# A change to a kernel

A Trainium2 kernel in Tile. Each change is traced through the code before it is run; then its result is given, and at the end why.

## The inputs

From the reference program:

~~~python
D_MODEL = 2048
BATCH = 1
SEQ = 256
DEPTH = 2
HGRN_DK = 128
HGRN_DV = 128
HGRN_HEADS = D_MODEL // (2 * HGRN_DV)
GDN_DK = 128
GDN_DV = 128
GDN_HEADS = D_MODEL // (2 * GDN_DV)
CONV_W = 4
CHUNK = 64
HGRN_KW = HGRN_HEADS * HGRN_DK
HGRN_VW = HGRN_HEADS * HGRN_DV
GDN_KW = GDN_HEADS * GDN_DK
GDN_VW = GDN_HEADS * GDN_DV
MIX_W = HGRN_VW + GDN_VW
IN_SPLITS = (HGRN_KW, HGRN_KW, HGRN_VW, HGRN_VW, GDN_KW, GDN_KW, GDN_VW, GDN_HEADS, GDN_HEADS, GDN_VW)
IN_W = sum(IN_SPLITS)
SB_HEADS = 16
SB_DH = D_MODEL // SB_HEADS
Q_BLOCK = 128
D_FF = 4 * D_MODEL
EPS = 1e-6
N_A_LAYERS = (DEPTH + 1) // 2
N_C_LAYERS = DEPTH // 2
kernel_name = "hgrn2_gdn_stickbreaking_hybrid"
_drawn_inputs = setup_inputs
def setup_inputs(seed: int = 0) -> dict:
    key = jax.random.key(seed)
    ks = jax.random.split(key, 20)
    def dense(k, shape, fan_in):
        return jax.random.normal(k, shape, jnp.float32) * (fan_in ** -0.5)
    def gain(k, shape):
        return 1.0 + 0.02 * jax.random.normal(k, shape, jnp.float32)
    dt = jnp.exp(jax.random.uniform(ks[5], (N_A_LAYERS, GDN_HEADS), jnp.float32,
                                    minval=float(np.log(1e-3)), maxval=float(np.log(1e-1))))
    return {
        "x": jax.random.normal(ks[0], (BATCH, SEQ, D_MODEL), jnp.float32),
        "mix_norm": gain(ks[1], (DEPTH, D_MODEL)),
        "a_w_in": dense(ks[2], (N_A_LAYERS, D_MODEL, IN_W), D_MODEL),
        "a_conv_w": dense(ks[3], (N_A_LAYERS, CONV_W, 2 * GDN_KW + GDN_VW), CONV_W),
        "a_a_log": jnp.log(jax.random.uniform(ks[4], (N_A_LAYERS, GDN_HEADS), jnp.float32,
                                              minval=1.0, maxval=16.0)),
        "a_dt_bias": dt + jnp.log(-jnp.expm1(-dt)),
        "a_lb_logits": 0.1 * jax.random.normal(ks[6], (N_A_LAYERS + 1, HGRN_KW), jnp.float32),
        "a_hgrn_norm": gain(ks[7], (N_A_LAYERS, HGRN_DV)),
        "a_gdn_norm": gain(ks[8], (N_A_LAYERS, GDN_DV)),
        "a_w_out": dense(ks[9], (N_A_LAYERS, MIX_W, D_MODEL), MIX_W),
        "c_w_qkv": dense(ks[10], (N_C_LAYERS, D_MODEL, 3 * SB_HEADS * SB_DH), D_MODEL),
        "c_w_o": dense(ks[11], (N_C_LAYERS, SB_HEADS * SB_DH, D_MODEL), SB_HEADS * SB_DH),
        "mlp_norm": gain(ks[12], (DEPTH, D_MODEL)),
        "mlp_w1": dense(ks[13], (DEPTH, D_MODEL, D_FF), D_MODEL),
        "mlp_w2": dense(ks[14], (DEPTH, D_FF, D_MODEL), D_FF),
        "final_norm": gain(ks[15], (D_MODEL,)),
    }
def setup_inputs(seed=0):
    import zlib
    import numpy as np
    out = dict(_drawn_inputs(seed))
    spreads = {}
    factors = {'mix_norm': 2.675,
     'a_lb_logits': 8.0,
     'a_hgrn_norm': 22.601,
     'a_gdn_norm': 22.859,
     'final_norm': 7.595,
     'mlp_norm': 8.0}
    for name, (base, spread) in spreads.items():
        noise = np.random.default_rng([zlib.crc32(name.encode()), seed]).standard_normal(out[name].shape)
        drawn = base * np.exp(spread * noise) if base else spread * noise
        out[name] = __import__('jax').numpy.asarray(drawn.astype(out[name].dtype))
    for name, factor in factors.items():
        out[name] = (out[name] * factor).astype(out[name].dtype)
    return out
~~~

## The kernel

This version passes the check below.

~~~python
from contextlib import ExitStack
import numpy as np
import concourse.bass as bass
import concourse.tile as tile
from concourse import mybir
from concourse._compat import with_exitstack
F32 = mybir.dt.float32
F32R = mybir.dt.float32r
U32 = mybir.dt.uint32
AF = mybir.ActivationFunctionType
ALU = mybir.AluOpType
PSUM = bass.MemoryType.PSUM
P = 128
T = 256
D = 2048
KT = D // P
KB = 8
NH = 8
CH = 4
EPS = 1e-6
LEVELS = 7
AHEAD = 3
PAIRS = [(i, 2) for i in range(0, KT - 2, 2)] + [(KT - 2, 1), (KT - 1, 1)]
SLOT = 4
C_ID, C_GT, C_LE, C_NT, C_MASK = 0, 1, 2, 3, 4
N_CST = 4 + LEVELS
G_MIX0, G_MLP0, G_MIX1, G_MLP1, G_FIN = (16 * i for i in range(5))
G_CONV = 80
G_LB0 = G_CONV + 96
G_LB1 = G_LB0 + 8
G_HN = G_LB1 + 8
G_GN = G_HN + 1
G_AL = G_GN + 1
G_DT = G_AL + 1
N_PRM = G_DT + 1
N_GDN = 3 * NH
N_HGR = 3 * NH
N_GATE = 2 * NH
@with_exitstack
def trunk_kernel(ctx, tc, xT, w_in, w_ab, w_out, w_qkv, w_o, w1, w2, prm_d, cst_d, outT):
    nc = tc.nc
    V, S, G, PE = nc.vector, nc.scalar, nc.gpsimd, nc.tensor
    S.preload_act_table_set("natural_log_exp_and_others")
    ctx.enter_context(tc.manual_schedule(engines={PE.engine}))
    const = ctx.enter_context(tc.tile_pool(name="const", bufs=1))
    keep = ctx.enter_context(tc.tile_pool(name="keep", bufs=1))
    wp = ctx.enter_context(tc.tile_pool(name="wp", bufs=4))
    ps_m = ctx.enter_context(tc.tile_pool(name="ps_m", bufs=3, space=PSUM))
    ps_x = ctx.enter_context(tc.tile_pool(name="ps_x", bufs=5, space=PSUM))
    small = ctx.enter_context(tc.tile_pool(name="small", bufs=2))
    def mm(out, lhsT, rhs, start=True, stop=True):
        return PE.matmul(out, lhsT, rhs, start=start, stop=stop)
    prm = const.tile([P, N_PRM], F32, name="prm")
    nc.scalar.dma_start(prm[:], prm_d)
    X = keep.tile([P, KT, T], F32, tag="X", name="x_in")
    def load_x(a, b):
        nc.sync.dma_start(X[:, a:b, :], xT[a:b].rearrange("k p t -> p k t"))
    load_x(0, 2)
    cst = const.tile([P, N_CST, P], F32, name="cst")
    ident, gt_m, le_m, nt_m = (cst[:, i, :] for i in range(4))
    ones_d = const.tile([P, P], F32, name="ones_d")
    G.memset(ones_d[:], 1.0 / D)
    ones_h = const.tile([P, P], F32, name="ones_h")
    G.memset(ones_h[:], 1.0 / P)
    ones = const.tile([P, P], F32, name="ones")
    G.memset(ones[:], 1.0)
    nones = const.tile([P, P], F32, name="nones")
    G.memset(nones[:], -1.0)
    reset = const.tile([P, T], F32, name="reset")
    G.memset(reset[:], 1.0)
    for i in range(4):
        G.memset(reset[:, 64 * i : 64 * i + 1], 0.0)
    eps = const.tile([P, 1], F32, name="eps")
    G.memset(eps[:], EPS)
    one = const.tile([P, 1], F32, name="one")
    G.memset(one[:], 1.0)
    stream = []
    def unit(u):
        for b in range(KT // KB):
            stream.append(u[b])
    for i in range(3):
        unit(w_in[i])
    unit(w_ab)
    for i in range(3, N_GDN + N_HGR + N_GATE):
        unit(w_in[i])
    for i in range(KT):
        unit(w_out[i])
    def mlp_units(layer):
        for c in range(CH):
            for j in range(KT):
                unit(w1[layer, c, j])
            for j in range(KT):
                unit(w2[layer, c, j])
    mlp_units(0)
    for i in range(48):
        unit(w_qkv[i])
    for i in range(KT):
        unit(w_o[i])
    mlp_units(1)
    ready = []
    state = {"split": 0, "used": 0}
    def pool_lo(n):
        n -= 2 * (N_GDN + 1)
        if n < -38:
            return V
        if n < 10:
            return G
        n -= 2 * (N_HGR + N_GATE)
        return G if -60 <= n < 2 and n % 2 == 0 else V
    def split_weights(src, eng):
        cols = src.shape[1] // KB
        raw = wp.tile([P, KB, P], F32, tag="raw", name="raw")[:, :, :cols]
        nc.sync.dma_start(raw[:], src.rearrange("p (k c) -> p k c", k=KB))
        hi = wp.tile([P, KB, P], F32R, tag="hi", name="whi")[:, :, :cols]
        S.copy(hi[:], raw[:])
        lo = wp.tile([P, KB, P], F32R, tag="lo", name="wlo")[:, :, :cols]
        eng.tensor_tensor(out=lo[:], in0=raw[:], in1=hi[:].bitcast(F32), op=ALU.subtract)
        return hi, lo
    def prefetch(upto):
        while state["split"] < min(len(stream), upto):
            n = state["split"]
            ready.append(split_weights(stream[n], pool_lo(n)))
            state["split"] += 1
    def next_weights():
        prefetch(state["used"] + AHEAD + 1)
        state["used"] += 1
        return ready.pop(0)
    chains = []
    def chain(gen):
        chains.append([1, gen])
    def tick():
        for c in list(chains):
            c[0] -= 1
            if c[0] <= 0:
                try:
                    c[0] = next(c[1])
                except StopIteration:
                    chains.remove(c)
    def drain(ok=lambda: not chains):
        while not ok():
            tick()
    def project(a, m=P):
        act, have = a
        ps = pm("pm")[:m]
        for b in range(KT // KB):
            hi, lo = next_weights()
            for j in range(KB):
                k = b * KB + j
                drain(lambda: k in have)
                mm(ps, hi[:, j, :], act[:, k, :, :], k == 0, False)
                mm(ps[:, 1, :], lo[:, j, :], act[:, k, 0, :], False, k == KT - 1)
                if j % SLOT == SLOT - 1:
                    tick()
        return ps
    def total(dst, ps, m=P):
        S.copy(dst, ps[:, 1, :])
        V.tensor_tensor(out=dst, in0=dst, in1=ps[:, 0, :], op=ALU.add)
    def pm(name):
        return ps_m.tile([P, 2, T], F32, tag="pm", name=name)
    def px(name):
        return ps_x.tile([P, 512], F32, tag="px", name=name)
    def new_h():
        return keep.tile([P, KT, 2, T], F32R, tag="h", name="h"), set()
    def new_o():
        return keep.tile([P, KT, 2, T], F32R, tag="o", name="o"), set()
    def halves(o, at, n, src):
        hi, lo = (o[0][:, at : at + n, i, :] for i in range(2))
        S.copy(hi, src)
        V.tensor_tensor(out=lo, in0=src, in1=hi.bitcast(F32), op=ALU.subtract)
        o[1].update(range(at, at + n))
    def normed(j, h, gain):
        act, have = h
        g = prm[:, gain + j : gain + j + 1]
        S.mul(act[:, j, 0, :], X[:, j, :], g)
        V.scalar_tensor_tensor(out=act[:, j, 1, :], in0=X[:, j, :], scalar=g, in1=act[:, j, 0, :].bitcast(F32),
                               op0=ALU.mult, op1=ALU.subtract)
        have.add(j)
    def squares(j, acc, eng):
        sq = small.tile([P, T], F32, tag="sq", name="sq")
        S.activation(sq[:], X[:, j, :], AF.Square)
        if j == 0:
            eng.tensor_copy(acc[:], sq[:])
        else:
            eng.tensor_tensor(out=acc[:], in0=acc[:], in1=sq[:], op=ALU.add)
    class Scale:
        def __init__(self, eng, col=False):
            self.eng, self.acc = eng, small.tile([P, T], F32, tag="acc", name="acc", bufs=1)
            self.want_col, self.ready = col, False
        def finish(self, wait=1):
            self.row = small.tile([P, T], F32, tag="R", name="R", bufs=2)
            if self.want_col:
                self.col = small.tile([P, 2], F32, tag="rcol", name="rcol", bufs=1)
            yield wait
            ps = px("ps_rms")
            mm(ps[:, :T], ones_d[:], self.acc[:])
            v = small.tile([P, T], F32, tag="rms_v", name="rms_v", bufs=1)
            S.activation(v[:], ps[:, :T], AF.Identity, bias=eps[:])
            y = small.tile([P, T], F32, tag="rms_y", name="rms_y", bufs=1)
            S.activation(y[:], v[:], AF.Ln)
            S.activation(y[:], y[:], AF.Exp, scale=-0.5)
            a = small.tile([P, T], F32, tag="rms_a", name="rms_a", bufs=1)
            V.tensor_tensor(out=a[:], in0=y[:], in1=y[:], op=ALU.mult)
            V.scalar_tensor_tensor(out=a[:], in0=v[:], scalar=-0.5, in1=a[:], op0=ALU.mult, op1=ALU.mult)
            V.scalar_tensor_tensor(out=self.row[:], in0=a[:], scalar=1.5, in1=y[:], op0=ALU.add, op1=ALU.mult)
            self.ready = True
            if self.want_col:
                yield 3
                ps = px("ps_rcol")
                for i in range(2):
                    PE.transpose(ps[:, i * P : (i + 1) * P], self.row[:, i * P : (i + 1) * P], ident)
                V.tensor_copy(self.col[:], ps[:, : 2 * P].rearrange("p (i c) -> p i c", i=2)[:, :, 0])
        def wait(self):
            drain(lambda: self.ready)
            return self.row
    def times(R, n):
        return R[:, None, :].to_broadcast([P, n, T])
    def log_sigmoid(out, x, t):
        S.activation(t, x, AF.Abs)
        S.activation(t, t, AF.Exp, scale=-1.0)
        S.activation(t, t, AF.Ln, bias=one[: t.shape[0]])
        V.scalar_tensor_tensor(out=out, in0=x, scalar=0.0, in1=t, op0=ALU.min, op1=ALU.subtract)
    h = new_h()
    scale = Scale(V)
    normed(0, h, G_MIX0)
    normed(1, h, G_MIX0)
    prefetch(1)
    for a, b in ((2, 5), (5, 8)):
        load_x(a, b)
        for j in range(a, b):
            normed(j, h, G_MIX0)
    prefetch(2)
    for a, b in ((8, 12), (12, 16)):
        load_x(a, b)
        for j in range(a, b):
            normed(j, h, G_MIX0)
    prefetch(4)
    nc.sync.dma_start(cst[:], cst_d)
    for j in range(KT):
        sq = small.tile([P, T], F32, tag="sq", name="sq")
        G.tensor_tensor(out=sq[:], in0=X[:, j, :], in1=X[:, j, :], op=ALU.mult)
        if j == 0:
            G.tensor_copy(scale.acc[:], sq[:])
        else:
            G.tensor_tensor(out=scale.acc[:], in0=scale.acc[:], in1=sq[:], op=ALU.add)
    chain(scale.finish(10))
    lb = const.tile([P, NH], F32, name="lb")
    oml = const.tile([P, NH], F32, name="oml")
    lbt = const.tile([P, 3, NH], F32, name="lbt")
    def lower_bounds():
        l0, l1 = prm[:, G_LB0 : G_LB0 + NH], prm[:, G_LB1 : G_LB1 + NH]
        V.tensor_tensor(out=lbt[:, 2, :], in0=l0, in1=l1, op=ALU.max)
        V.tensor_tensor(out=lbt[:, 0, :], in0=l0, in1=lbt[:, 2, :], op=ALU.subtract)
        V.tensor_tensor(out=lbt[:, 1, :], in0=l1, in1=lbt[:, 2, :], op=ALU.subtract)
        S.activation(lbt[:, 0:2, :], lbt[:, 0:2, :], AF.Exp)
        V.tensor_tensor(out=lbt[:, 2, :], in0=lbt[:, 0, :], in1=lbt[:, 1, :], op=ALU.add)
        V.reciprocal(lbt[:, 2, :], lbt[:, 2, :])
        V.tensor_tensor(out=lb[:], in0=lbt[:, 0, :], in1=lbt[:, 2, :], op=ALU.mult)
        V.tensor_scalar(out=oml[:], in0=lb[:], scalar1=-1.0, scalar2=1.0, op0=ALU.mult, op1=ALU.add)
    AB = 40
    with tc.tile_pool(name="mix", bufs=2) as mix:
        on = None
        heads_done = set()
        decays_ready = []
        def big(tag):
            return mix.tile([P, 3, T + 3], F32, tag=tag, name=tag, bufs=1 if tag == "c" else 2)
        def flat(tag):
            return mix.tile([P, T], F32, tag=tag, name=tag)
        def pair(tag):
            return mix.tile([P, 2, P], F32, tag=tag, name=tag)
        gtok = mix.tile([P, 2, AB], F32, name="gtok", bufs=1)
        nbeta = mix.tile([P, 2, NH], F32, name="nbeta", bufs=1)
        dec0 = mix.tile([P, NH], F32, name="dec0", bufs=1)
        nega = mix.tile([NH, 1], F32, name="nega", bufs=1)
        def decays(pab, R):
            ab, abt, gb = (big(n)[:AB, 0, :T] for n in "zcy")
            total(ab, pab)
            V.tensor_tensor(out=ab[:], in0=ab, in1=R[:AB, :], op=ALU.mult)
            V.tensor_scalar(out=ab[0:8, :], in0=ab[0:8, :], scalar1=prm[0:8, G_DT : G_DT + 1], scalar2=None, op0=ALU.add)
            S.activation(nega[:], prm[0:8, G_AL : G_AL + 1], AF.Exp)
            log_sigmoid(gb[:], ab[:], abt[:])
            S.activation(gb[32:AB, :], gb[32:AB, :], AF.Exp)
            V.scalar_tensor_tensor(out=gb[0:8, :], in0=ab[0:8, :], scalar=0.0, in1=abt[0:8, :], op0=ALU.max, op1=ALU.add)
            V.tensor_scalar(out=gb[0:8, :], in0=gb[0:8, :], scalar1=nega[:], scalar2=-1.0, op0=ALU.mult, op1=ALU.mult)
            yield 4
            pgt = px("pgt")
            for i in range(2):
                PE.transpose(pgt[:, i * 64 : i * 64 + AB], gb[:, i * P : (i + 1) * P], ident[:AB, :AB])
            V.tensor_copy(gtok[:], pgt[:, :128].rearrange("p (i c) -> p i c", i=2)[:, :, :AB])
            V.tensor_scalar(out=nbeta[:], in0=gtok[:, :, 32:AB], scalar1=-1.0, scalar2=None, op0=ALU.mult)
            yield 1
            pdec = px("pdec")
            mm(pdec[:, 0:8], gt_m, gtok[:, 0, 0:8])
            S.activation(dec0[:], pdec[:, 0:8], AF.Exp)
            decays_ready.append(True)
        def head_norm(po, w, dst):
            sq = mix.tile([P, T], F32, tag="hn_sq", name="hn_sq")
            S.activation(sq[:], po, AF.Square)
            yield 1
            ps = px("ps_hn")
            mm(ps[:, :T], ones_h[:], sq[:])
            S.activation(sq[:], ps[:, :T], AF.Ln, bias=eps[:])
            S.activation(sq[:], sq[:], AF.Exp, scale=-0.5)
            V.scalar_tensor_tensor(out=dst, in0=po, scalar=w, in1=sq[:], op0=ALU.mult, op1=ALU.mult)
        def halfwise(a, hs):
            return a[:].rearrange("p i (n m) -> p (i n) m", m=2 * hs)
        def gdn_head(hd, z, R):
            G.memset(z[:, :, 0:3], 0.0)
            V.tensor_tensor(out=z[:, :, 3:], in0=z[:, :, 3:], in1=times(R, 3), op=ALU.mult)
            c = big("c")[:, :, :T]
            for i in range(3):
                w = G_CONV + 4 * (8 * i + hd)
                S.mul(c[:, i, :], z[:, i, 0:T], prm[:, w : w + 1])
                for j in range(1, 4):
                    V.scalar_tensor_tensor(out=c[:, i, :], in0=z[:, i, j : j + T], scalar=prm[:, w + j : w + j + 1],
                                           in1=c[:, i, :], op0=ALU.mult, op1=ALU.add)
                yield 1
            y = big("y")[:, :, :T]
            log_sigmoid(y[:], c[:], y[:])
            S.activation(y[:], y[:], AF.Exp)
            V.tensor_tensor(out=y[:], in0=y[:], in1=c[:], op=ALU.mult)
            sq = c[:, 0:2, :]
            S.activation(sq[:], y[:, 0:2, :], AF.Square)
            yield 4
            ps = px("ps_l2")
            mm(ps[:].rearrange("p (a t) -> p a t", a=2), ones[:], sq)
            rs = z[:, 0:2, :T]
            S.activation(rs[:], ps[:].rearrange("p (a t) -> p a t", a=2), AF.Ln, bias=eps[:])
            S.activation(rs[:], rs[:], AF.Exp, scale=-0.5)
            qk = mix.tile([P, 2, T], F32, tag="qk", name="qk")
            V.scalar_tensor_tensor(out=qk[:, 0, :], in0=y[:, 0, :], scalar=float(P) ** -0.5, in1=rs[:, 0, :],
                                   op0=ALU.mult, op1=ALU.mult)
            V.tensor_tensor(out=qk[:, 1, :], in0=y[:, 1, :], in1=rs[:, 1, :], op=ALU.mult)
            while not decays_ready:
                yield 1
            gh = pair("gh")
            for i in range(2):
                S.mul(gh[:, i, :], le_m, gtok[:, i, hd : hd + 1])
            Y = pair("Y")
            S.copy(Y[:], cst[:, C_ID, None, :].to_broadcast([P, 2, P]))
            yield 2
            pd = px("ps_d")
            mm(pd[:, : 2 * P], gt_m, gh[:].rearrange("p i t -> p (i t)"))
            mm(pd[:, 2 * P : 3 * P], ones[:], gh[:, 1, :])
            E = mix.tile([P, 3, P], F32, tag="E", name="E")
            S.activation(E[:], pd[:, : 3 * P].rearrange("p (i t) -> p i t", i=3), AF.Exp)
            Em = pair("Em")
            G.affine_select(out=Em[:], in_=E[:, 0:2, :], pattern=[[0, 2], [1, P]], base=0, channel_multiplier=-1,
                            compare_op=ALU.is_ge, fill=0.0)
            yield 1
            pk = px("ps_kk")
            for i in range(2):
                mm(pk[:, i * 2 * P : (i + 1) * 2 * P].rearrange("p (a t) -> p a t", a=2),
                   qk[:, 1, i * P : (i + 1) * P], qk[:, :, i * P : (i + 1) * P])
            pk4 = pk[:].rearrange("p (i a t) -> p i a t", i=2, a=2)
            MT = pair("MT")
            for i in range(2):
                V.scalar_tensor_tensor(out=MT[:, i, :], in0=pk4[:, i, 1, :], scalar=nbeta[:, i, hd : hd + 1],
                                       in1=E[:, i, :], op0=ALU.mult, op1=ALU.mult)
            V.copy_predicated(halfwise(Y, 1)[:, :, 1:], mask(0), halfwise(MT, 1)[:, :, 1:])
            Xi = pair("Xi")
            V.transpose(Xi[:].rearrange("p i t -> p (i t)"), Y[:].rearrange("p i t -> p (i t)"))
            qkT = pair("qkT")
            V.tensor_tensor(out=qkT[:], in0=pk4[:, :, 0, :], in1=Em[:], op=ALU.mult)
            yield 1
            pt = px("ps_tr")
            for i in range(2):
                PE.transpose(pt[:, i * P : (i + 1) * P], y[:, 2, i * P : (i + 1) * P], ident)
            PE.transpose(pt[:, 2 * P : 3 * P], qk[:, 1, 0:P], ident)
            v = pair("v")
            S.copy(v[:], pt[:, : 2 * P].rearrange("p (i c) -> p i c", i=2))
            kd = mix.tile([P, P], F32, tag="kd", name="kd")
            S.mul(kd[:], pt[:, 2 * P : 3 * P], dec0[:, hd : hd + 1])
            qkd = pair("qkd")
            V.tensor_tensor(out=qkd[:], in0=qk[:, :, P:], in1=E[:, 2:3, :].to_broadcast([P, 2, P]), op=ALU.mult)
            yield 1
            for l in range(1, LEVELS):
                hs = 1 << l
                pu = px("ps_u")
                for i in range(2):
                    mm(pu[:, i * P : (i + 1) * P], MT[:, i, :], Xi[:, i, :])
                U = pair("U")
                S.copy(U[:], pu[:, : 2 * P].rearrange("p (i c) -> p i c", i=2))
                yield 1
                pz = px("ps_z")
                for i in range(2):
                    mm(pz[:, i * 64 : (i + 1) * 64].rearrange("p (n m) -> p n m", m=hs), U[:, i, :],
                       Y[:, i, :].rearrange("p (n m) -> p n m", m=2 * hs)[:, :, hs:])
                V.copy_predicated(halfwise(Y, hs)[:, :, hs:], mask(l), pz[:, :P].rearrange("p (n m) -> p n m", m=hs))
                if l < 5:
                    Xi = pair("Xi")
                    V.transpose(Xi[:].rearrange("p i t -> p (i t)"), Y[:].rearrange("p i t -> p (i t)"))
                elif l == 5:
                    for b in (0, 64):
                        V.transpose(Xi[b + 32 : b + 64, :, b : b + 32], Y[b : b + 32, :, b + 32 : b + 64])
                yield 1
            vn = pair("vn")
            pv = px("ps_vn")
            mm(pv[:, 0:P], Y[:, 0, :], v[:, 0, :])
            S.mul(vn[:, 0, :], pv[:, 0:P], gtok[:, 0, 32 + hd : 33 + hd])
            yield 1
            pS = px("ps_s")
            mm(pS[:, 0:P], kd[:], vn[:, 0, :])
            St = mix.tile([P, P], F32, tag="St", name="St")
            S.copy(St[:], pS[:, 0:P])
            yield 2
            pr = px("ps_r")
            mm(pr[:, 0:P], qkd[:, 1, :], St[:])
            V.tensor_tensor(out=v[:, 1, :], in0=v[:, 1, :], in1=pr[:, 0:P], op=ALU.subtract)
            yield 1
            pv1 = px("ps_vn1")
            mm(pv1[:, 0:P], Y[:, 1, :], v[:, 1, :])
            S.mul(vn[:, 1, :], pv1[:, 0:P], gtok[:, 1, 32 + hd : 33 + hd])
            yield 1
            po = px("ps_o")
            mm(po[:, 0:P], vn[:, 0, :], qkT[:, 0, :])
            mm(po[:, P:T], St[:], qkd[:, 0, :], True, False)
            mm(po[:, P:T], vn[:, 1, :], qkT[:, 1, :], False, True)
            yield from head_norm(po[:, :T], prm[:, G_GN : G_GN + 1], on[:, hd, :])
            heads_done.add(hd)
        def mask(l):
            return cst[:, C_MASK + l, :].rearrange("p (n m) -> p n m", m=1 << l).bitcast(U32)
        def hgrn_head(hd, z, R):
            z = z[:, :, 3:]
            V.tensor_tensor(out=z[:], in0=z[:], in1=times(R, 3), op=ALU.mult)
            c, y = big("c")[:, :, :T], big("y")[:, :, :T]
            ls, l = c[:, 0:2, :], y[:, 0:2, :]
            log_sigmoid(ls, z[:, 0:2, :], l)
            S.activation(ls[:], ls[:], AF.Exp)
            q = y[:, 2, :]
            V.tensor_tensor(out=q[:], in0=z[:, 0, :], in1=ls[:, 0, :], op=ALU.mult)
            lf = c[:, 2, :]
            S.activation(lf[:], ls[:, 1, :], AF.Ln, bias=lb[:, hd : hd + 1], scale=oml[:, hd : hd + 1])
            k = y[:, 0, :]
            V.scalar_tensor_tensor(out=k[:], in0=z[:, 1, :], scalar=0.0, in1=l[:, 1, :], op0=ALU.max, op1=ALU.add)
            S.activation(k[:], k[:], AF.Exp, scale=-1.0)
            S.mul(k[:], k[:], oml[:, hd : hd + 1])
            bc = flat("bc")
            V.tensor_tensor_scan(out=bc[:], data0=reset[:], data1=lf[:], initial=0.0, op0=ALU.mult, op1=ALU.add)
            t01 = mix.tile([P, 1], F32, tag="ht01", name="ht01")
            V.tensor_tensor(out=t01[:], in0=bc[:, 63:64], in1=bc[:, 127:128], op=ALU.add)
            yield 2
            pt = px("ps_htr")
            v = pair("v")
            for i in range(2):
                PE.transpose(pt[:, i * P : (i + 1) * P], z[:, 2, i * P : (i + 1) * P], ident)
            S.copy(v[:], pt[:, : 2 * P].rearrange("p (i c) -> p i c", i=2))
            yield 5
            att = mix.tile([P, 3, P], F32, tag="E", name="att")
            diag = att[:, 0:2, :]
            pdg = px("ps_dg")
            for i in range(2):
                mm(pdg[:, i * P : (i + 1) * P], k[:, i * P : (i + 1) * P], q[:, i * P : (i + 1) * P])
            V.tensor_tensor(out=diag, in0=pdg[:, :T].rearrange("p (i t) -> p i t", i=2),
                            in1=cst[:, C_ID, None, :].to_broadcast([P, 2, P]), op=ALU.mult)
            def level(l):
                hs = 1 << l
                E = flat("Y")
                if l < 6:
                    nb = T // (2 * hs)
                    b3 = bc[:].rearrange("p (n m) -> p n m", n=nb)
                    d = flat("hd")
                    G.tensor_tensor(out=d[:].rearrange("p (n m) -> p n m", n=nb), in0=b3,
                                    in1=b3[:, :, hs - 1 : hs].to_broadcast([P, nb, 2 * hs]), op=ALU.subtract)
                    d3, E3 = (a[:].rearrange("p (n m) -> p n m", n=nb) for a in (d, E))
                    S.activation(E3[:, :, :hs], d3[:, :, :hs], AF.Exp, scale=-1.0)
                    S.activation(E3[:, :, hs:], d3[:, :, hs:], AF.Exp)
                elif l == 6:
                    b3, E3 = (a[:].rearrange("p (n m) -> p n m", n=2) for a in (bc, E))
                    S.activation(E3[:, :, hs:], b3[:, :, hs:], AF.Exp)
                    for i in range(2):
                        S.activation(E3[:, i, :hs], b3[:, i, :hs], AF.Exp, scale=-1.0, bias=b3[:, i, 63:64])
                else:
                    S.activation(E[:, 0:64], bc[:, 0:64], AF.Exp, scale=-1.0, bias=t01[:])
                    S.activation(E[:, 64:128], bc[:, 64:128], AF.Exp, scale=-1.0, bias=bc[:, 127:128])
                    S.activation(E[:, 128:192], bc[:, 128:192], AF.Exp)
                    S.activation(E[:, 192:256], bc[:, 192:256], AF.Exp, bias=bc[:, 191:192])
                W = flat("W")
                nb = T // (2 * hs)
                q3, k3, E3, W3 = (a[:].rearrange("p (n m) -> p n m", n=nb) for a in (q, k, E, W))
                V.tensor_tensor(out=W3[:, :, hs:], in0=q3[:, :, hs:], in1=E3[:, :, hs:], op=ALU.mult)
                V.tensor_tensor(out=W3[:, :, :hs], in0=k3[:, :, :hs], in1=E3[:, :, :hs], op=ALU.mult)
                return W
            Ws = [level(0)]
            yield 2
            for l in range(LEVELS + 1):
                hs = 1 << l
                if l < LEVELS:
                    Ws.append(level(l + 1))
                W = Ws.pop(0)
                pa = px("ps_a")
                if l == LEVELS:
                    mm(pa[:, :P], W[:, :P], W[:, P:])
                    S.copy(att[:, 2, :], pa[:, :P])
                else:
                    for i in range(2):
                        mm(pa[:, i * 64 : (i + 1) * 64].rearrange("p (n m) -> p n m", m=hs), W[:, i * P : (i + 1) * P],
                           W[:, i * P : (i + 1) * P].rearrange("p (n m) -> p n m", m=2 * hs)[:, :, hs:])
                    V.copy_predicated(halfwise(diag, hs)[:, :, hs:], mask(l), pa[:, :P].rearrange("p (n m) -> p n m", m=hs))
                yield 1
            po = px("ps_ho")
            mm(po[:, :T].rearrange("p (i t) -> p i t", i=2), v[:, 0, :], att[:, 0:3:2, :], True, False)
            mm(po[:, P:T], v[:, 1, :], att[:, 1, :], False, True)
            yield from head_norm(po[:, :T], prm[:, G_HN : G_HN + 1], on[:, NH + hd, :])
            heads_done.add(NH + hd)
        def three():
            z = big("z")
            for i in range(3):
                total(z[:, i, 3:], project(h))
            return z
        def gate(o, at, z, n, R):
            V.tensor_tensor(out=z, in0=z, in1=times(R, n), op=ALU.mult)
            ls = big("y")[:, :n, :T]
            log_sigmoid(ls, z, ls)
            S.activation(ls, ls, AF.Exp)
            V.tensor_tensor(out=ls, in0=ls, in1=z, op=ALU.mult)
            while not set(range(at, at + n)) <= heads_done:
                yield 1
            V.tensor_tensor(out=ls, in0=ls, in1=on[:, at : at + n, :], op=ALU.mult)
            halves(o, at, n, ls)
        z = three()
        R = scale.wait()
        on = keep.tile([P, KT, T], F32, tag="X", name="on")
        chain(gdn_head(0, z, R))
        chain(decays(project(h, AB), R))
        lower_bounds()
        for hd in range(1, NH):
            chain(gdn_head(hd, three(), R))
        for hd in range(NH):
            chain(hgrn_head(hd, three(), R))
        o = new_o()
        for at, n in PAIRS:
            z = big("z")[:, :n, 3:]
            for i in range(n):
                total(z[:, i, :], project(h))
            chain(gate(o, at, z, n, R))
        drain()
    X = keep.tile([P, KT, T], F32, tag="X", name="x_res")
    for i in range(4):
        nc.gpsimd.dma_start(X[:, 4 * i : 4 * i + 4, :], xT[4 * i : 4 * i + 4].rearrange("k p t -> p k t"))
    def add_to_x(o, each=None):
        for i in range(KT):
            ps = project(o)
            for part in range(2):
                V.tensor_tensor(out=X[:, i, :], in0=X[:, i, :], in1=ps[:, part, :], op=ALU.add)
            if each is not None:
                each(i)
    def to_norm(o, gain, col=False):
        h, scale = new_h(), Scale(G, col)
        def each(j):
            normed(j, h, gain)
            squares(j, scale.acc, G)
        add_to_x(o, each)
        chain(scale.finish(4))
        return h, scale
    def mlp(h, scale, after):
        for c in range(CH):
            o = new_o()
            for at, n in PAIRS:
                t = small.tile([P, 2, T], F32, tag="relu", name="relu")[:, :n, :]
                for i in range(n):
                    total(t[:, i, :], project(h))
                V.scalar_tensor_tensor(out=t[:], in0=t[:], scalar=0.0, in1=times(scale.wait(), n), op0=ALU.max, op1=ALU.mult)
                S.activation(t[:], t[:], AF.Square)
                halves(o, at, n, t[:])
            if c < CH - 1:
                add_to_x(o)
        return after(o)
    h, scale = to_norm(o, G_MLP0)
    h, scale = mlp(h, scale, lambda o: to_norm(o, G_MIX1, True))
    with tc.tile_pool(name="sb", bufs=2) as sb:
        R2 = sb.tile([P, 2, T], F32, name="R2", bufs=1)
        atts = []
        N3 = 3 * P
        def strict(a):
            blocks = a[:].rearrange("p (i t) -> p i t", i=3)[:, 0:3:2, :]
            G.affine_select(out=blocks, in_=blocks, pattern=[[0, 2], [1, P]], base=0, channel_multiplier=-1,
                            compare_op=ALU.is_gt, fill=0.0)
        def weights_of_head(hd, qk):
            V.tensor_tensor(out=qk[:], in0=qk[:], in1=R2[:], op=ALU.mult)
            yield 2
            pz = px("ps_sz")
            mm(pz[:, :T], qk[:, 1, :P], qk[:, 0, :])
            mm(pz[:, T:N3], qk[:, 1, P:], qk[:, 0, P:])
            z = sb.tile([P, N3], F32, tag="sz", name="sz")
            S.copy(z[:], pz[:, :N3])
            l = sb.tile([P, N3], F32, tag="sl", name="sl")
            S.activation(l[:], z[:], AF.Abs)
            S.activation(l[:], l[:], AF.Exp, scale=-1.0)
            S.activation(l[:], l[:], AF.Ln, bias=one[:])
            V.scalar_tensor_tensor(out=l[:], in0=z[:], scalar=0.0, in1=l[:], op0=ALU.max, op1=ALU.add)
            strict(l)
            yield 5
            pc = px("ps_sc")
            mm(pc[:, :T], nt_m, l[:, :T], True, False)
            mm(pc[:, P:T], nones[:], l[:, T:], False, True)
            mm(pc[:, T:N3], nt_m, l[:, T:])
            V.tensor_tensor(out=z[:], in0=z[:], in1=pc[:, :N3], op=ALU.add)
            a = sb.tile([P, N3], F32, tag="satt", name="satt", bufs=16)
            S.activation(a[:], z[:], AF.Exp)
            strict(a)
            atts.append(a)
        def outputs(o, i, vT, rcol):
            vs = []
            yield 1
            for j in range(2):
                pt = px("ps_str")
                v = sb.tile([P, 2, P], F32, tag="sv", name="sv", bufs=3)
                for n in range(2):
                    PE.transpose(pt[:, n * P : (n + 1) * P], vT[:, j, n * P : (n + 1) * P], ident)
                for n in range(2):
                    S.mul(v[:, n, :], pt[:, n * P : (n + 1) * P], rcol[:, n : n + 1])
                vs.append(v)
            yield 1
            for j in range(2):
                hd, v = 2 * i + j, vs[j]
                drain(lambda: len(atts) > hd)
                a = atts[hd]
                po = px("ps_so")
                mm(po[:, :T], v[:, 0, :], a[:, :T], True, False)
                mm(po[:, P:T], v[:, 1, :], a[:, T:], False, True)
                halves(o, hd, 1, po[:, :T].rearrange("p (i t) -> p i t", i=1))
        for hd in range(16):
            qk = sb.tile([P, 2, T], F32, tag="sqk", name="sqk")
            for i in range(2):
                total(qk[:, i, :], project(h))
            if hd == 0:
                R = scale.wait()
                S.mul(R2[:, 0, :], R[:], float(P) ** -0.5)
                V.tensor_copy(R2[:, 1, :], R[:])
            chain(weights_of_head(hd, qk))
        o = new_o()
        for i in range(8):
            vT = sb.tile([P, 2, T], F32, tag="svT", name="svT")
            for j in range(2):
                total(vT[:, j, :], project(h))
            chain(outputs(o, i, vT, scale.col))
        h, scale = to_norm(o, G_MLP1)
    fin = []
    def last(o):
        scale = Scale(V)
        xg = keep.tile([P, KT, T], F32, tag="h", name="xg")
        def each(j):
            S.mul(xg[:, j, :], X[:, j, :], prm[:, G_FIN + j : G_FIN + j + 1])
            squares(j, scale.acc, V)
        add_to_x(o, each)
        chain(scale.finish(1))
        R = scale.wait()
        out = outT.rearrange("k p t -> p k t")
        for i, n, eng, q in ((11, 5, G, nc.gpsimd), (0, 4, V, nc.sync), (4, 4, V, nc.scalar), (8, 3, V, nc.sync)):
            y = xg[:, i : i + n, :]
            eng.tensor_tensor(out=y, in0=y, in1=R[:, None, :].to_broadcast([P, n, T]), op=ALU.mult)
            q.dma_start(out[:, i : i + n, :], y)
    mlp(h, scale, last)
def constants():
    c = np.zeros((P, N_CST, P), np.float32)
    r, s = np.arange(P)[:, None], np.arange(P)[None, :]
    c[:, C_ID] = r == s
    c[:, C_GT] = r > s
    c[:, C_LE] = r <= s
    c[:, C_NT] = -1.0 * (r >= s)
    for l in range(LEVELS):
        hs = 1 << l
        full = (r // (2 * hs) == s // (2 * hs)) & (r % (2 * hs) < hs) & (s % (2 * hs) >= hs)
        c[:, C_MASK + l] = np.tile(full.reshape(P, -1, 2 * hs)[:, :, hs:].reshape(P, 64), (1, 2))
    return c
def units(w):
    K, N = w.shape
    u = w.reshape(K // (KB * P), KB, P, N // P, P).transpose(3, 0, 2, 1, 4)
    return np.ascontiguousarray(u).reshape(N // P, K // (KB * P), P, KB * P)
def columns(v):
    return np.asarray(v).reshape(-1, P).T
def lay_out(i):
    w = i["a_w_in"][0]
    hq, hf, hi, hg, gq, gk, gv = (np.arange(1024) + 1024 * n for n in range(7))
    ga, gb, gg = np.arange(7168, 7176), np.arange(7176, 7184), np.arange(7184, 8208)
    order = []
    for hd in range(NH):
        s = slice(hd * P, (hd + 1) * P)
        order += [gq[s], gk[s], gv[s]]
    for hd in range(NH):
        s = slice(hd * P, (hd + 1) * P)
        order += [hq[s], hf[s], hi[s]]
    order += [gg, hg]
    arrays = {"w_in": units(w[:, np.concatenate(order)])}
    ab = np.zeros((D, 40), np.float32)
    ab[:, 0:8], ab[:, 32:40] = w[:, ga], w[:, gb]
    arrays["w_ab"] = np.ascontiguousarray(ab.reshape(KT // KB, KB, P, 40).transpose(0, 2, 1, 3)).reshape(KT // KB, P, KB * 40)
    arrays["w_out"] = units(np.roll(i["a_w_out"][0], 1024, axis=0))
    w = i["c_w_qkv"][0]
    order = []
    for hd in range(16):
        order += [np.arange(hd * P, (hd + 1) * P), np.arange(hd * P, (hd + 1) * P) + D]
    order.append(np.arange(2 * D, 3 * D))
    arrays["w_qkv"] = units(w[:, np.concatenate(order)])
    arrays["w_o"] = units(i["c_w_o"][0])
    arrays["w1"] = np.stack([units(a).reshape(CH, KT, KT // KB, P, KB * P) for a in i["mlp_w1"]])
    arrays["w2"] = np.stack([np.stack([units(b) for b in a.reshape(CH, D, D)]) for a in i["mlp_w2"]])
    prm = np.zeros((P, N_PRM), np.float32)
    for at, v in ((G_MIX0, i["mix_norm"][0]), (G_MLP0, i["mlp_norm"][0]), (G_MIX1, i["mix_norm"][1]),
                  (G_MLP1, i["mlp_norm"][1]), (G_FIN, i["final_norm"])):
        prm[:, at : at + KT] = columns(v)
    prm[:, G_CONV : G_CONV + 96] = i["a_conv_w"][0].T.reshape(24, P, 4).transpose(1, 0, 2).reshape(P, 96)
    prm[:, G_LB0 : G_LB0 + 8], prm[:, G_LB1 : G_LB1 + 8] = columns(i["a_lb_logits"][0]), columns(i["a_lb_logits"][1])
    prm[:, G_HN], prm[:, G_GN] = i["a_hgrn_norm"][0], i["a_gdn_norm"][0]
    prm[:8, G_AL], prm[:8, G_DT] = i["a_a_log"][0], i["a_dt_bias"][0]
    arrays["prm"] = prm
    arrays["cst"] = constants()
    arrays["xT"] = np.ascontiguousarray(i["x"][0].T).reshape(KT, P, T)
    return arrays
_ORDER = ["xT", "w_in", "w_ab", "w_out", "w_qkv", "w_o", "w1", "w2", "prm", "cst"]
def kernel(**inputs):
    import concourse.bacc as bacc
    from concourse.bass_utils import run_bass_kernel_spmd
    arrays = lay_out({k: np.asarray(v) for k, v in inputs.items()})
    nc = bacc.Bacc("TRN2", target_bir_lowering=False, num_devices=1)
    args = [nc.dram_tensor(f"in_{n}", arrays[n].shape, F32, kind="ExternalInput").ap() for n in _ORDER]
    out = nc.dram_tensor("outT", (KT, P, T), F32, kind="ExternalOutput").ap()
    with tile.TileContext(nc) as tc:
        trunk_kernel(tc, *args, out)
    r = run_bass_kernel_spmd(nc, [{f"in_{n}": arrays[n] for n in _ORDER}], core_ids=[0])
    return np.ascontiguousarray(r.results[0]["outT"].reshape(D, T).T).reshape(1, T, D)
~~~

## The check

Each version is built for the chip and then run in the instruction-level simulator with its race detector on. The run must end, and the outputs must be finite and agree with the reference within bounds. A version can fail by a data race, a semaphore race, a deadlock, NaN or inf, wrong values, a read of memory that it has not written, or a refusal by the build. The simulator fills memory that was never written with NaN and refuses most reads of bytes that still belong to an earlier tile. Tile gives a tile its slot at its first write; tiles of one tag take their slots in the order in which the code first writes them, while other ready work may be reordered; a deadlock over slots is found when the kernel is built.

## Change 1, to the kernel above

~~~diff
--- before.py
+++ after.py
@@ -242,7 +242,7 @@
             G.tensor_copy(scale.acc[:], sq[:])
         else:
             G.tensor_tensor(out=scale.acc[:], in0=scale.acc[:], in1=sq[:], op=ALU.add)
-    chain(scale.finish(10))
+    chain(scale.finish(12))
     lb = const.tile([P, NH], F32, name="lb")
     oml = const.tile([P, NH], F32, name="oml")
     lbt = const.tile([P, 3, NH], F32, name="lbt")
@@ -281,7 +281,7 @@
             S.activation(gb[32:AB, :], gb[32:AB, :], AF.Exp)
             V.scalar_tensor_tensor(out=gb[0:8, :], in0=ab[0:8, :], scalar=0.0, in1=abt[0:8, :], op0=ALU.max, op1=ALU.add)
             V.tensor_scalar(out=gb[0:8, :], in0=gb[0:8, :], scalar1=nega[:], scalar2=-1.0, op0=ALU.mult, op1=ALU.mult)
-            yield 4
+            yield 6
             pgt = px("pgt")
             for i in range(2):
                 PE.transpose(pgt[:, i * 64 : i * 64 + AB], gb[:, i * P : (i + 1) * P], ident[:AB, :AB])
@@ -320,7 +320,7 @@
             V.tensor_tensor(out=y[:], in0=y[:], in1=c[:], op=ALU.mult)
             sq = c[:, 0:2, :]
             S.activation(sq[:], y[:, 0:2, :], AF.Square)
-            yield 4
+            yield 4 if hd else 10
             ps = px("ps_l2")
             mm(ps[:].rearrange("p (a t) -> p a t", a=2), ones[:], sq)
             rs = z[:, 0:2, :T]
~~~

### Trace

1. The diff, hunk by hunk.
   - `scale.finish(10)` becomes 12: the first RMS matmul (`ps_rms`, tag `px`) is emitted two ticks later.
   - `decays`: `yield 4` becomes 6, ahead of the `pgt` transposes of `gb`.
   - `gdn_head`: `yield 4 if hd else 10` parses as `yield (4 if hd else 10)`. Head 0 waits 10 ticks, the others 4, before `mm(ps..., ones[:], sq)`, which reads `sq = c[:, 0:2, :]`.
   No shape, tag or operand changes. What moves is the position of PE instructions in the PE stream, which `tc.manual_schedule(engines={PE.engine})` keeps as written.

2. Tick arithmetic. `project` runs 2 blocks of 8 and ticks at j = 3 and 7, so 4 ticks per call. A chain starts with count 1, so it runs at the first tick after `chain`; a `yield n` at tick t resumes at t+n.

3. Hunk one. `finish` starts at tick 1 and yields 12, so it resumes at tick 13. `three()` supplies ticks 1 to 12. Could `scale.wait()` spin or read an unmade `row`? `drain(lambda: self.ready)` makes tick 13, which emits the matmul, writes `self.row` and sets `ready`. The three `total` calls of `three()` need only `z` slots and the projections, not R. Closed by that `drain`.

4. Count again from `chain(gdn_head(0, z, R))`, as A1, A2, and so on. `project(h, AB)` is evaluated before `decays` is chained, giving A1 to A4.
   - A1: head 0 scales z, takes `c = big("c")`, convolves i=0, `yield 1`.
   - A2: i=1. A3: i=2.
   - A4: `y = big("y")`, log_sigmoid, SiLU, the squares into `c[:, 0:2, :]`, then the changed yield of 10.
   Head 0 resumes at A14; before the change at A8.

5. `decays` is chained after A4, and `three()` for head 1 supplies A5 to A16.
   - A5: `ab, abt, gb = (big(n)[:AB, 0, :T] for n in "zcy")`, `total(ab, pab)`, `log_sigmoid(gb[:], ab[:], abt[:])`, the rest on `gb`, then yield 6.
   - A11: `PE.transpose(pgt..., gb...)`. Before the change this was A9.

6. Slots at A5. `big` gives tag `c` `bufs=1`, tags `z` and `y` two. `ab` takes the second z slot and `gb` the second y slot, both free. Tag `c` has one slot, held by head 0's tile. `abt` is first written by `S.activation(t, x, AF.Abs)`. That write needs head 0's `c` released, which requires every accessor of it to finish. The last accessor is the PE matmul that reads `sq`, emitted at A14.

7. Can the transposes at A11 run without `abt`? `gb` is written by `V.scalar_tensor_tensor(out=out, in0=x, scalar=0.0, in1=t, ...)` with t = `abt`, and again with `in1=abt[0:8, :]`. So `gb` depends on `abt`. The chain is: `pgt` transpose (PE, A11) needs `gb`; `gb` needs `abt`; `abt` needs the only `c` slot; that slot needs the `ps_l2` matmul (PE, A14). The PE stream places A11 before A14. The PE cannot reach the matmul until the transposes have gone, so the cycle closes. In the passing version the matmul sat at A8 and the transposes at A9, one tick in the right order.

8. Could other engines' reordering break the cycle? Both PE instructions are on the manually ordered engine, and the dependency through `abt` is data plus slot. Tag `c` is first written in code order, head 0 and then `abt`, and head 0's tile is already holding the slot. No freedom remains.

9. Remaining place: tag `pm`, 3 slots. Head 1's `z` also waits for a z slot, since `ab` and head 0's `z` are both held until after A14. Its projections i=0 and i=1 keep two `pm` slots; i=2 (A13 to A16) takes the slot freed by `pab`, and A14 falls inside it. This alone would just fit, so it adds no second cycle.

10. Weighing. Step 7 is independent of timing and is met when slots and PE order are resolved, before anything runs. No unordered access, unwritten read or numerical change appears elsewhere. The forecast is a deadlock over the single `c` slot, found by the build.

Verdict before the run: it deadlocks (chance of passing: 3 in 100).

### Result

The version deadlocked.

~~~text
DeadlockException: Deadlock detected!
Tile Y_1109 (needed by I-1110, InstTensorCopy from kernel.py::339) is waiting for a slot of tag 'Y' (without tag= or offset=, a tile's tag is its name) of pool 'mix' (bufs=2); all of that tag's slots are held by Y_596, Y_809.
Tile z_445 (needed by I-656, InstMemset from kernel.py::307) is waiting for a slot of tag 'z' (without tag= or offset=, a tile's tag is its name) of pool 'mix' (bufs=2); all of that tag's slots are held by z_220, z_461.
Tile c_462 (needed by I-469, InstActivation from kernel.py::218) is waiting for a slot of tag 'c' (without tag= or offset=, a tile's tag is its name) of pool 'mix' (bufs=1); all of that tag's slots are held by c_386.
Tile whi_566 (needed by I-567, InstTensorCopy from kernel.py::115) is waiting for a slot of tag 'hi' of pool 'wp' (bufs=4); all of that tag's slots are held by whi_449, whi_486, whi_511, whi_533.
Tile raw_733 (needed by I-734, InstDMACopy from kernel.py::113) is waiting for a slot of tag 'raw' (without tag= or offset=, a tile's tag is its name) of pool 'wp' (bufs=4); all of that tag's slots are held by raw_564, raw_598, raw_631, raw_685.
If the tiles on a line above must be live at the same time, raise bufs= for their tag or give some of them another tag.
  line 718, in kernel: with tile.TileContext(nc) as tc:
~~~

## Trying a fix

Step 7 found this cycle: c_462 is `abt`, and c_386, head 0's tile, holds the single `c` slot. The other four lines follow from that block. The 10-tick wait outruns `decays`' `yield 6`, so the `pgt` transposes must wait until A14.

~~~diff
--- before.py
+++ after.py
@@ -282,5 +282,5 @@
             V.scalar_tensor_tensor(out=gb[0:8, :], in0=ab[0:8, :], scalar=0.0, in1=abt[0:8, :], op0=ALU.max, op1=ALU.add)
             V.tensor_scalar(out=gb[0:8, :], in0=gb[0:8, :], scalar1=nega[:], scalar2=-1.0, op0=ALU.mult, op1=ALU.mult)
-            yield 6
+            yield 9
             pgt = px("pgt")
             for i in range(2):
~~~

`decays` resumes at A5 + 9 = A14, after head 0 in the same tick, because `tick` walks `chains` in order. The `ps_l2` matmul then precedes the transposes. Both longer waits stay. Head 0 now reaches its `ps_d` matmuls at A18, closer to head 1 at A26. The two `Xi` and `Y` slots still come free from earlier PE instructions, and head 1's three `pm` slots last until A16. A missed slot order remains the risk. Chance of passing: 88 in 100.

The patched version passed the check.

The run confirms that resuming `decays` at A14, behind head 0 in the same tick, breaks the cycle, though nothing ran on a chip. It cures the fault, and all three waits stay longer than in the passing kernel. Given up against change 1 are three ticks for `pgt` and two for head 0's `ps_d`. Giving `abt` another tag is another place to mend.

## Why change 1 failed

The deciding rule, slot order against fixed PE order, comes from the code and the message: `manual_schedule` keeps the PE order as written, so the matmul that frees the one `c` slot must stand before any transpose that needs the next tile of that tag.

On a chip. The build stops while the instructions are being ordered, so no program exists and nothing reaches a chip.

The trace in hindsight. Step 7 decided it, on the counts of steps 4 and 5, and the message confirms its pair of `c` tiles. Step 6's claim that `ab` takes the second z slot fits the holders in the message. Step 9's claim that the z wait alone would just fit in three `pm` slots is borne out: the patched version keeps that wait and passes. Step 3's worry over `scale.finish(12)` is settled: the patched version keeps that line.

To carry over. When a yield moves a matmul or transpose in a hand-ordered PE stream, recount the ticks of every chain sharing a tag whose slots can all be held. The PE instruction that releases a slot must be written before any PE instruction that depends on the tile waiting for that slot.
